# A change to a kernel

A Trainium2 kernel in Tile. Each change is traced through the code before it is run; then its result is given, and at the end why.

## The inputs

From the reference program:

~~~python
D_MODEL = 1024
BATCH = 1
SEQ = 512
DEPTH = 2
N_EVEN = (DEPTH + 1) // 2
N_ODD = DEPTH // 2
ROPE_THETA = 10000.0
NORM_EPS = 1e-6
Q_BLOCK = 128
HG_W = D_MODEL // 2
HGRN_HEAD_DIM = 128
HGRN_HEADS = HG_W // HGRN_HEAD_DIM
HGRN_CHUNK = 64
MLA_NOPE_DIM = 128
MLA_ROPE_DIM = 64
MLA_V_DIM = 128
MLA_HEADS = (D_MODEL - HG_W) // MLA_V_DIM
MLA_Q_LORA = 3 * D_MODEL // 8
MLA_KV_LORA = D_MODEL // 4
MLA_QK_DIM = MLA_NOPE_DIM + MLA_ROPE_DIM
MLA_SCALE = MLA_QK_DIM ** -0.5
AB_SIZES = (HG_W,) * 5 + (MLA_Q_LORA, MLA_KV_LORA, MLA_ROPE_DIM)
AB_IN = sum(AB_SIZES)
AB_SPLITS = tuple(int(s) for s in np.cumsum(AB_SIZES)[:-1])
AB_MIX = HG_W + MLA_HEADS * MLA_V_DIM
DIFF_HEAD_DIM = 64
DIFF_HEADS = D_MODEL // (2 * DIFF_HEAD_DIM)
DIFF_SCALE = DIFF_HEAD_DIM ** -0.5
C_IN = 3 * D_MODEL
FFN_HIDDEN = ((8 * D_MODEL + 3 * 256 - 1) // (3 * 256)) * 256
kernel_name = 'hgrn2_mla_diffattn_hybrid_encoder'
F32 = jnp.float32
_drawn_inputs = setup_inputs
def setup_inputs(seed: int = 0) -> dict:
    key = jax.random.key(seed)
    ks = jax.random.split(key, 22)
    def w(i, shape, fan_in):
        return jax.random.normal(ks[i], shape, F32) * (fan_in ** -0.5)
    def gain(i, shape):
        return 1.0 + 0.02 * jax.random.normal(ks[i], shape, F32)
    return {
        'x': jax.random.normal(ks[0], (BATCH, SEQ, D_MODEL), F32),
        'norm_attn': gain(1, (DEPTH, D_MODEL)),
        'norm_ffn': gain(2, (DEPTH, D_MODEL)),
        'ffn_w_gate': w(3, (DEPTH, D_MODEL, FFN_HIDDEN), D_MODEL),
        'ffn_w_up': w(4, (DEPTH, D_MODEL, FFN_HIDDEN), D_MODEL),
        'ffn_w_down': w(5, (DEPTH, FFN_HIDDEN, D_MODEL), FFN_HIDDEN),
        'ab_w_in': w(6, (N_EVEN, D_MODEL, AB_IN), D_MODEL),
        'hgrn_lower_bound': 0.5 * jax.random.normal(ks[7], (2, N_EVEN + 1, HG_W), F32),
        'hgrn_out_norm': gain(8, (N_EVEN, HG_W)),
        'mla_q_norm': gain(9, (N_EVEN, MLA_Q_LORA)),
        'mla_w_uq': w(10, (N_EVEN, MLA_Q_LORA, MLA_HEADS * MLA_QK_DIM), MLA_Q_LORA),
        'mla_kv_norm': gain(11, (N_EVEN, MLA_KV_LORA)),
        'mla_w_ukv': w(12, (N_EVEN, MLA_KV_LORA, MLA_HEADS * (MLA_NOPE_DIM + MLA_V_DIM)), MLA_KV_LORA),
        'ab_w_out': w(13, (N_EVEN, AB_MIX, D_MODEL), AB_MIX),
        'c_w_in': w(14, (N_ODD, D_MODEL, C_IN), D_MODEL),
        'diff_lambda_q1': 0.1 * jax.random.normal(ks[15], (N_ODD, DIFF_HEAD_DIM), F32),
        'diff_lambda_k1': 0.1 * jax.random.normal(ks[16], (N_ODD, DIFF_HEAD_DIM), F32),
        'diff_lambda_q2': 0.1 * jax.random.normal(ks[17], (N_ODD, DIFF_HEAD_DIM), F32),
        'diff_lambda_k2': 0.1 * jax.random.normal(ks[18], (N_ODD, DIFF_HEAD_DIM), F32),
        'diff_out_norm': gain(19, (N_ODD, 2 * DIFF_HEAD_DIM)),
        'c_w_out': w(20, (N_ODD, D_MODEL, D_MODEL), D_MODEL),
        'final_norm': gain(21, (D_MODEL,)),
    }
def setup_inputs(seed=0):
    import zlib
    import numpy as np
    out = dict(_drawn_inputs(seed))
    spreads = {}
    factors = {'hgrn_out_norm': 34.011,
     'mla_q_norm': 8.0,
     'mla_kv_norm': 8.0,
     'diff_lambda_k2': 3.996,
     'diff_out_norm': 31.93,
     'final_norm': 7.573,
     'norm_ffn': 8.0}
    for name, (base, spread) in spreads.items():
        noise = np.random.default_rng([zlib.crc32(name.encode()), seed]).standard_normal(out[name].shape)
        drawn = base * np.exp(spread * noise) if base else spread * noise
        out[name] = __import__('jax').numpy.asarray(drawn.astype(out[name].dtype))
    for name, factor in factors.items():
        out[name] = (out[name] * factor).astype(out[name].dtype)
    return out
~~~

## The kernel

This version passes the check below. Parts that the changes do not touch are left out, as marked.

~~~python
import math
from contextlib import ExitStack
import numpy as np
import concourse.bass as bass
import concourse.tile as tile
from concourse import mybir
F32 = mybir.dt.float32
F32R = mybir.dt.float32r
U8 = mybir.dt.uint8
AF = mybir.ActivationFunctionType
ALU = mybir.AluOpType
AX = mybir.AxisListType
T = 512
D = 1024
FFN = 2816
NB = 4
EPS = 1e-6
HD = 128
MLA_SCALE = 192 ** -0.5
DIFF_SCALE = 64 ** -0.5
LAMBDA_INIT = 0.8 - 0.6 * math.exp(-0.3)
GROUPS = [(0, 8), (8, 8), (16, 6)]
VA, VF, VO, VQ, VKV, VD, VL = 0, 16, 32, 36, 39, 41, 42
NV = 58
def ap(t, off, dims):
    a = t[:]
    return bass.AP(a.tensor, a.offset + off, [list(a.ap[0])] + [list(d) for d in dims])
# ... lines 28 to 39 left out
    for hp in range(4):
# ... lines 41 to 47 left out
def ffn_plan(l):
    plan = []
    for g0, gn in GROUPS:
# ... lines 51 to 59 left out
    return plan
def drain(gen):
    while True:
        try:
            next(gen)
        except StopIteration as e:
            return e.value
def weave(*threads):
    state = [[0.0, 1.0 / n, g] for g, n in threads]
    while state:
        t = min(state, key=lambda s: s[0])
        try:
            next(t[2])
            t[0] += t[1]
        except StopIteration:
            state.remove(t)
TWO = [(0, 128), (128, 128)]
class Kernel:
    def __init__(self, ctx, tc, ins, out):
        self.tc, self.nc, self.ins, self.out = tc, tc.nc, ins, out
        self.const = ctx.enter_context(tc.tile_pool(name="const", bufs=1))
        self.pool = ctx.enter_context(tc.tile_pool(name="work", bufs=1))
        self.wp = ctx.enter_context(tc.tile_pool(name="weights", bufs=1))
        self.psum = ctx.enter_context(tc.tile_pool(name="psum", bufs=1, space=bass.MemoryType.PSUM))
# ... lines 84 to 95 left out
    def name(self, s):
        self.n += 1
        return f"{s}{self.n}"
    def s2(self, name, dt=F32):
        return self.pool.tile([128, 512], dt, tag="s2", name=self.name(name), bufs=18)
    def s4(self, name, dt=F32):
        return self.pool.tile([128, 2, 512], dt, tag="s4", name=self.name(name), bufs=19)
    def s8(self, name, dt=F32):
        return self.pool.tile([128, 4, 512], dt, tag="s8", name=self.name(name), bufs=6)
    def small(self, name, n, dt=F32):
        return self.pool.tile([128, n], dt, tag=f"small{n}", name=self.name(name), bufs=8)
    def mm(self, name="mm"):
        return self.psum.tile([128, 512], F32, tag="mm", name=self.name(name), bufs=2)
    def at(self, name="at"):
        return self.psum.tile([128, 512], F32, tag="at", name=self.name(name), bufs=6)
    def operand(self, n=8):
        store = {}
        def get(k):
            if k // 2 not in store:
                store[k // 2] = (self.s4("oph", F32R), self.s4("opl", F32R))
            return tuple(t[:, k % 2, :] for t in store[k // 2])
        return get
    def _load(self):
# ... lines 119 to 122 left out
        raw = self.wp.tile([128, 1024], F32, tag="raw", name=self.name("raw"), bufs=2)
# ... lines 124 to 139 left out
    def _split(self):
# ... lines 141 to 145 left out
        _, _, kn, _, cn = self.plan[i]
        n = kn * cn
        raw = self.raws.pop(i)
        hi = self.wp.tile([128, 1024], F32R, tag="whi", name=self.name("whi"), bufs=4)
        lo = self.wp.tile([128, 1024], F32R, tag="wlo", name=self.name("wlo"), bufs=4)
# ... lines 151 to 155 left out
    def weight(self, *key, ahead=2):
        i = self.n_used
        assert self.plan[i] == key, (self.plan[i], key)
        self.n_used += 1
        while self.n_split <= min(i + ahead, len(self.plan) - 1):
            self._split()
        _, _, kn, _, cn = key
        hi, lo = self.splits.pop(i)
        return tuple(t[:, :kn * cn].rearrange("p (k n) -> p k n", k=kn) for t in (hi, lo))
    def mm3(self, ps, lhs, rhs, first, last):
        mm = self.nc.tensor.matmul
        mm(ps, lhsT=lhs[0], rhs=rhs[0], start=first, stop=False)
        mm(ps, lhsT=lhs[0], rhs=rhs[1], start=False, stop=False)
        mm(ps, lhsT=lhs[1], rhs=rhs[0], start=False, stop=last)
    def hi_lo(self, src, hi, lo, scale=None):
        nc = self.nc
        if scale is None:
            nc.scalar.copy(hi, src)
            nc.vector.tensor_sub(lo, src, hi.bitcast(F32))
        else:
            nc.scalar.activation(hi, src, AF.Copy, scale=scale)
            nc.vector.scalar_tensor_tensor(lo, src, scale, hi.bitcast(F32), ALU.mult, ALU.subtract)
    def features(self, w, cols, ks, xop, bank=None):
        outs = [(bank or self.mm)() for _ in TWO]
        k_all = [k for k0, kn in ks for k in range(k0, k0 + kn)]
        for k0, kn in ks:
            wt = self.weight(w, k0, kn, cols, 256)
            for ps, (off, n) in zip(outs, TWO):
                for k in range(k0, k0 + kn):
                    self.mm3(ps[:], tuple(v[:, k - k0, off:off + n] for v in wt), xop(k),
                             k == k_all[0], k == k_all[-1])
                    if (k - k0) % 2 == 1 and not (k == k_all[-1] and ps is outs[-1]):
                        yield
        return outs
    def values(self, w, cols, xop, r):
        V = self.s4("v")
        wt = [self.weight(w, k, 4, cols, 256, ahead=a) for k, a in ((0, 2), (4, 1))]
        for b2 in range(2):
            ps = self.mm()
            for i in range(2):
                b = 2 * b2 + i
                for k in range(8):
                    self.mm3(ps[:, 256 * i:256 * i + 256], tuple(v[:, b * 128:(b + 1) * 128] for v in xop(k)),
                             tuple(v[:, k % 4, :] for v in wt[k // 4]), k == 0, k == 7)
                    if k % 4 == 3 and (i, k) != (1, 7):
                        yield
            for i in range(2):
                b = 2 * b2 + i
                self.nc.scalar.activation(V[:, b2, 256 * i:256 * i + 256], ps[:, 256 * i:256 * i + 256], AF.Copy,
                                          scale=r[:, b:b + 1])
            yield
        return V
    def token_rsqrt(self, ss, n):
        nc = self.nc
        m = self.small("ms", 4)
        nc.vector.tensor_scalar(m[:], ss, 1.0 / n, EPS, ALU.mult, ALU.add)
        r = self.small("rt", 4)
        nc.gpsimd.tensor_tensor(out=r[:], in0=m[:], in1=self.mhalf[:], op=ALU.pow)
        return r
    def spread(self, r):
        nc = self.nc
        ps = self.at("bc")
        for b in range(NB):
            nc.tensor.matmul(ps[:, b * 128:(b + 1) * 128], lhsT=r[:, b:b + 1].broadcast_to([128, 128]),
                             rhs=self.ident, start=True, stop=True)
        R = self.s2("R")
        nc.scalar.copy(R[:], ps[:])
        return R
    def sum_squares(self, sqs):
        nc = self.nc
        ps = self.at("ss")
        for b in range(NB):
            for i, s in enumerate(sqs):
                nc.tensor.matmul(ps[:, b:b + 1], lhsT=s[:, b * 128:(b + 1) * 128], rhs=self.ones[:, 0:1],
                                 start=i == 0, stop=i == len(sqs) - 1)
        return ps[:, 0:NB]
    def rms(self, sqs, n):
        r = self.token_rsqrt(self.sum_squares(sqs), n)
        return r, self.spread(r)
    def square(self, src):
        s = self.s2("sq")
        self.nc.scalar.activation(s[:], src, AF.Square)
        return s
    def back(self, o, scale):
        nc = self.nc
        n = self.s2("on")
        nc.vector.tensor_mul(n[:].rearrange("p (b v) -> p b v", b=NB), o[:].rearrange("p (b v) -> p b v", b=NB),
                             scale[:].unsqueeze(2).broadcast_to([128, NB, 128]))
        ps = self.at("ot")
        for b in range(NB):
            sl = slice(b * 128, (b + 1) * 128)
            nc.tensor.transpose(out=ps[:, sl], in_=n[:, sl], identity=self.ident)
        return ps
    def head_rsqrt(self, o):
        ss = self.small("hss", 4)
        for b in range(NB):
            sl = slice(b * 128, (b + 1) * 128)
            self.nc.scalar.activation(self.junk[:], o[:, sl], AF.Square, accum_out=ss[:, b:b + 1])
        return self.token_rsqrt(ss[:], HD)
    def load_x(self):
        xs = [self.s8("xs"), self.s8("xs")]
        for b in range(NB):
            self.nc.sync.dma_start(ap(xs[b // 2], 1024 * (b % 2), [[1, 1024]]),
                                   self.ins["x"][0, b * 128:(b + 1) * 128, :])
        return xs
    def x_block(self, xs, k):
        ps = self.at("xt")
        for b in range(NB):
            self.nc.tensor.transpose(out=ps[:, b * 128:(b + 1) * 128],
                                     in_=ap(xs[b // 2], 1024 * (b % 2) + 128 * k, [[1, 128]]), identity=self.ident)
        return ps
    def setup(self):
        nc, ins = self.nc, self.ins
        c = self.const
        cst = c.tile([128, 1152], F32, name="cst")
        self.mask = c.tile([128, 7, 128], U8, name="mask")
        self.vec = c.tile([128, NV], F32, name="vec")
        self.junk = c.tile([128, 128], F32, name="junk")
        self.ones = c.tile([128, 4], F32, name="ones")
        self.mhalf = c.tile([128, 4], F32, name="mhalf")
        self.ident, self.cos, self.sin = cst[:, 0:128], cst[:, 128:640], cst[:, 640:1152]
        nc.vector.memset(self.ones[:], 1.0)
        nc.vector.memset(self.mhalf[:], -0.5)
# ... lines 279 to 302 left out
        self.lb = c.tile([128, 2, 4], F32, name="lb")
        self.oml = c.tile([128, 2, 4], F32, name="oml")
        self.omlc = c.tile([128, 2, 4], F32, name="omlc")
        m = c.tile([128, 2, 4], F32, name="lbm")
        e = c.tile([128, 2, 2, 4], F32, name="lbe")
# ... lines 308 to 316 left out
        pr = c.tile([128, 2, 64], F32, name="lampr")
        lv = lam4[:, 0:256].rearrange("p (a b n) -> p a b n", a=2, b=2)
        nc.vector.tensor_mul(pr[:], lv[:, :, 0, :], lv[:, :, 1, :])
        le = c.tile([128, 2], F32, name="lame")
        nc.vector.tensor_reduce(le[:], pr[:], axis=AX.X, op=ALU.add)
        nc.scalar.activation(le[:], le[:], AF.Exp)
        self.neglam = c.tile([128, 1], F32, name="neglam")
        nc.vector.tensor_sub(self.neglam[:], le[:, 1:2], le[:, 0:1])
        nc.vector.tensor_scalar_add(self.neglam[:], self.neglam[:], -LAMBDA_INIT)
        self.dgain = c.tile([128, 1], F32, name="dgain")
        nc.vector.tensor_scalar_mul(self.dgain[:], self.vec[:, VD:VD + 1], 1.0 - LAMBDA_INIT)
        xg = self.operand()
        ss = self.small("ss", 4)
# ... lines 330 to 333 left out
        for k in range(8):
            ps = self.x_block(xs, k)
            self.hi_lo(ps[:], *xg(k), scale=self.vec[:, VA + k:VA + k + 1])
        return xg, self.token_rsqrt(ss[:], D)
    def x(self, k):
        return self.xT[k // 4][:, k % 4, :]
    def reload_x(self):
        xs = self.load_x()
        self.xT = [self.s8("xT"), self.s8("xT")]
        for k in range(8):
            ps = self.x_block(xs, k)
            self.nc.scalar.copy(self.x(k), ps[:])
            yield
    def residual(self, j, ps, gain, xg, acc):
        nc = self.nc
        nc.vector.tensor_add(self.x(j), self.x(j), ps)
        if xg is None:
            return
        self.hi_lo(self.x(j), *xg(j), scale=self.vec[:, gain + j:gain + j + 1])
        s = self.square(self.x(j))
        if len(acc) == 0 or j >= 6:
            acc.append(s)
        else:
            nc.gpsimd.tensor_add(acc[0][:], acc[0][:], s[:])
    def projection(self, w, ks, op, gain=None, xg=None, acc=None):
        for jp in range(4):
            outs = yield from self.features(w, 256 * jp, ks, op)
            for i, ps in enumerate(outs):
                self.residual(2 * jp + i, ps[:], gain, xg, acc)
    def gates(self, p, R, r, xg, st):
        nc = self.nc
        V = yield from self.values("ab_in", 1536 + 256 * p, xg, r)
        st += [dict(F=self.s4("F"), QK=self.s8("QK"), V=V) for _ in range(2)]
        for d, base in ((0, 512), (1, 1024)):
            outs = yield from self.features("ab_in", base + 256 * p, ((0, 4), (4, 4)), xg)
            for i, ps in enumerate(outs):
                h = 2 * p + i
                z = self.s2("z")
                nc.vector.tensor_mul(z[:], ps[:], R[:])
                sp = self.s2("sp")
                nc.scalar.activation(sp[:], z[:], AF.Sigmoid)
                nc.scalar.activation(z[:], z[:], AF.Sigmoid, scale=-1.0)
                f, k = st[i]["F"][:, d, :], st[i]["QK"][:, 3 * d, :]
                nc.vector.tensor_scalar(f, sp[:], self.oml[:, d, h:h + 1], self.lb[:, d, h:h + 1], ALU.mult, ALU.add)
                nc.vector.tensor_scalar_mul(k, z[:], self.omlc[:, d, h:h + 1])
        for nm, base in (("q", 0), ("g", 2048)):
            outs = yield from self.features("ab_in", base + 256 * p, ((0, 4), (4, 4)), xg)
            for i, ps in enumerate(outs):
                z = self.s2("z")
                nc.vector.tensor_mul(z[:], ps[:], R[:])
                s = self.s2(nm)
                nc.scalar.activation(s[:], z[:], AF.Sigmoid)
                nc.gpsimd.tensor_mul(s[:], z[:], s[:])
                st[i][nm] = s
                if nm == "q":
                    nc.vector.tensor_mul(st[i]["QK"][:, 2, :], s[:], st[i]["F"][:, 0, :])
                    nc.vector.tensor_mul(st[i]["QK"][:, 1, :], s[:], st[i]["F"][:, 1, :])
    def hgrn(self, h, st, oa):
        nc = self.nc
        F, QK, V, q, g = (st[n] for n in ("F", "QK", "V", "q", "g"))
        AT = self.s8("AT")
        diag = ap(AT, 0, [[640, 4], [1, 128]])
        kk = self.s2("kk")
        nc.gpsimd.tensor_add(kk[:], QK[:, 0, :], QK[:, 3, :])
        ps = self.at("lv")
# ... lines 399 to 403 left out
        def level(m, kc, qc):
            ps = self.at("lv")
            for b in range(NB):
                sl = slice(b * 128, (b + 1) * 128)
                nc.tensor.matmul(ps[:, sl], lhsT=kc[:, sl], rhs=qc[:, sl], start=True, stop=True)
            mk = self.mask[:, m.bit_length() - 1, :].unsqueeze(1).broadcast_to([128, NB, 128])
            nc.vector.copy_predicated(diag, mk, ps[:].rearrange("p (b t) -> p b t", b=NB))
        m, todo = 1, None
        while m <= 64:
# ... lines 413 to 419 left out
            if todo is not None:
                level(*todo)
            todo = (m, kc, qc)
            m *= 2
            yield
        ps = self.at("lv")
        for b in range(NB):
            ks, qs = (0, 2) if b % 2 == 0 else (3, 1)
            o = b ^ 1
            nc.tensor.matmul(ps[:, b * 128:(b + 1) * 128], lhsT=QK[:, ks, b * 128:(b + 1) * 128],
                             rhs=QK[:, qs, o * 128:(o + 1) * 128], start=True, stop=True)
        self.merge(F, QK, 128)
        level(*todo)
        nc.scalar.copy(ap(AT, 128, [[1280, 2], [384, 2], [1, 128]]),
                       ps[:].rearrange("p (a b t) -> p a b t", a=2, b=2))
        yield
        for half, (ks, qs) in enumerate(((0, 2), (3, 1))):
            ps = self.at("lv")
            t0 = 256 * (1 - half)
            for i in range(2):
                b = 2 * half + i
                nc.tensor.matmul(ps[:, 256 * i:256 * i + 256], lhsT=QK[:, ks, b * 128:(b + 1) * 128],
                                 rhs=QK[:, qs, t0:t0 + 256], start=True, stop=True)
            nc.scalar.copy(AT[:, 2 * half:2 * half + 2, t0:t0 + 256],
                           ps[:].rearrange("p (b t) -> p b t", b=2))
        yield
        po = self.at("o")
        for t in range(NB):
            for s in range(NB):
                c0 = 256 * (s % 2) + 128 * (h % 2)
                nc.tensor.matmul(po[:, t * 128:(t + 1) * 128], lhsT=AT[:, s, t * 128:(t + 1) * 128],
                                 rhs=V[:, s // 2, c0:c0 + 128], start=s == 0, stop=s == NB - 1)
        r = self.head_rsqrt(po)
        yield
        yield
        ps = self.back(po, r)
        o = self.s2("oh")
        nc.vector.scalar_tensor_tensor(o[:], ps[:], self.vec[:, VO + h:VO + h + 1], g[:], ALU.mult, ALU.mult)
        self.hi_lo(o[:], *oa(h))
        yield
    def merge(self, F, QK, m):
        nc = self.nc
        n = 256 // m
        for slot, half, other in ((2, 1, 0), (0, 0, 1)):
            v = ap(QK, 512 * slot + half * m, [[512, 2], [2 * m, n], [1, m]])
            f = ap(F, other * m, [[512, 2], [2 * m, n], [0, m]])
            nc.vector.tensor_mul(v, v, f)
        if m < 128:
            f = ap(F, 0, [[512, 2], [2 * m, n]])
            nc.gpsimd.tensor_mul(f, f, ap(F, m, [[512, 2], [2 * m, n]]))
    def rope(self, src, hi, lo):
        nc = self.nc
        sw = self.s2("sw")
        for i in range(4):
            nc.scalar.dma_start(sw[32 * i:32 * i + 32, :], src[32 * (i ^ 1):32 * (i ^ 1) + 32, :])
        def rest():
            nc.gpsimd.tensor_mul(src[:], src[:], self.cos)
            nc.vector.tensor_mul(sw[:], sw[:], self.sin)
            nc.vector.tensor_add(sw[:], src[:], sw[:])
            self.hi_lo(sw[:], hi, lo)
        return rest
    def later(self, gen, *todo, steps=5):
        i = 0
        while True:
            try:
                next(gen)
            except StopIteration as e:
                value = e.value
                break
            i += 1
            if i == steps:
                for f in todo:
                    f()
            yield
        if i < steps:
            for f in todo:
                f()
        return value
    def softmax(self, ps, scale):
        nc = self.nc
        m = self.small("mx", 1)
        nc.vector.reduce_max(m[:], ps, axis=AX.X)
        nc.vector.tensor_scalar_mul(m[:], m[:], -scale)
        p = self.s2("p")
        l = self.small("l", 1)
        nc.scalar.activation(p[:], ps, AF.Exp, bias=m[:], scale=scale, accum_out=l[:])
        return p, l
    def turned(self, a):
        nc = self.nc
        ps = self.at("pt")
        for s in range(NB):
            nc.tensor.transpose(out=ps[:, s * 128:(s + 1) * 128], in_=a[:, s * 128:(s + 1) * 128], identity=self.ident)
        pt = self.s2("pt")
        nc.scalar.copy(pt[:], ps[:])
        return pt
    def attend(self, pt, V, c0, po, tb):
        for s in range(NB):
            c = 256 * (s % 2) + c0
            self.nc.tensor.matmul(po[:, tb * 128:(tb + 1) * 128], lhsT=pt[:, s * 128:(s + 1) * 128],
                                  rhs=V[:, s // 2, c:c + 128], start=s == 0, stop=s == NB - 1)
    def pipeline(self, units, *stages):
        state = {}
        for i in range(len(units) + stages[-1][0]):
            for delay, stage in reversed(stages):
                if 0 <= i - delay < len(units):
                    u = units[i - delay]
                    state[u] = stage(u, state.get(u))
                    if state[u] is not None:
                        yield
    def latents(self, R, xg, st):
        nc = self.nc
        store = [self.s4("lat", F32R) for _ in range(5)]
        parts = [(t[:, 0, :], t[:, 1, :]) for t in store]
        sqs = []
        def evac(i, ps):
            z = self.s2("z")
            nc.vector.tensor_mul(z[:], ps[:], R[:])
            sqs.append(self.square(z[:]))
            self.hi_lo(z[:], *parts[i], scale=self.vec[:, VQ + i:VQ + i + 1])
        full = ((0, 4), (4, 4))
        o0 = yield from self.features("ab_in", 2560, full, xg)
        evac(0, o0[0])
        evac(1, o0[1])
        o1 = yield from self.features("ab_in", 2816, full, xg)
        evac(2, o1[0])
        evac(3, o1[1])
        pkv, pkr = yield from self.features("ab_in", 3072, full, xg)
        _, Rq = self.rms(sqs[0:3], 384)
        evac(4, pkv)
        kz = self.s2("kz")
        nc.vector.tensor_mul(kz[:], pkr[:], R[:])
        kr = self.s4("kr", F32R)
        todo = [self.rope(kz, kr[:, 0, :], kr[:, 1, :])]
        st["kr"] = kr
        wq = [self.weight("uq", k, 1, 0, 768, ahead=a) for k, a in ((0, 2), (1, 1), (2, 0))]
        st["qr"], st["qn"] = [], []
        for p in range(2):
            ps = self.mm()
            for k in range(3):
                self.mm3(ps[:], tuple(w[:, 0, 512 + 128 * p:640 + 128 * p] for w in wq[k]), parts[k], k == 0, k == 2)
            z = self.s2("z")
            nc.vector.tensor_mul(z[:], ps[:], Rq[:])
            t = self.s4("qr", F32R)
            todo.append(self.rope(z, t[:, 0, :], t[:, 1, :]))
            st["qr"].append(t)
            yield
        r_kv, Rkv = self.rms(sqs[3:5], 256)
        for h in range(4):
            ps = self.mm()
            for k in range(3):
                self.mm3(ps[:], tuple(w[:, 0, 128 * h:128 * h + 128] for w in wq[k]), parts[k], k == 0, k == 2)
            z = self.s2("z")
            nc.vector.tensor_mul(z[:], ps[:], Rq[:])
            t = self.s4("qn", F32R)
            self.hi_lo(z[:], t[:, 0, :], t[:, 1, :])
            st["qn"].append(t)
            if todo:
                todo.pop(0)()
            yield
        wkv = [self.weight("ukv", k, 1, 0, 1024, ahead=a) for k, a in ((0, 1), (1, 1))]
        st["V"] = [self.s4("v"), self.s4("v")]
        for b in range(NB):
            ps = self.mm()
            for k in range(2):
                wv = tuple(w[:, 0, :].rearrange("p (h c) -> p h c", h=4)[:, :, 128:256] for w in wkv[k])
                xv = tuple(v[:, b * 128:(b + 1) * 128] for v in parts[3 + k])
                self.mm3(ps[:], xv, wv, k == 0, k == 1)
            for p in range(2):
                nc.scalar.activation(st["V"][p][:, b // 2, 256 * (b % 2):256 * (b % 2) + 256],
                                     ps[:, 256 * p:256 * p + 256], AF.Copy, scale=r_kv[:, b:b + 1])
            yield
        st["kn"] = []
        for h in range(4):
            ps = self.mm()
            for k in range(2):
                self.mm3(ps[:], tuple(w[:, 0, 256 * h:256 * h + 128] for w in wkv[k]), parts[3 + k], k == 0, k == 1)
            z = self.s2("z")
            nc.vector.tensor_mul(z[:], ps[:], Rkv[:])
            t = self.s4("kn", F32R)
            self.hi_lo(z[:], t[:, 0, :], t[:, 1, :])
            st["kn"].append(t)
            yield
    def mla_heads(self, st, op):
        nc = self.nc
        heads = {}
        def score(u, _):
            h, tb = u
            kr, qr, qn, kn = st["kr"], st["qr"][h // 2], st["qn"][h], st["kn"][h]
            rs = slice(64 * (h % 2), 64 * (h % 2) + 64)
            if tb == 0:
                heads[h] = self.small("ls", 4)
            sl = slice(tb * 128, (tb + 1) * 128)
            ps = self.at("sc")
            self.mm3(ps[:], (qn[:, 0, sl], qn[:, 1, sl]), (kn[:, 0, :], kn[:, 1, :]), True, False)
            self.mm3(ps[:], (qr[rs, 0, sl], qr[rs, 1, sl]), (kr[rs, 0, :], kr[rs, 1, :]), False, True)
            p, l = self.softmax(ps[:], MLA_SCALE)
            nc.vector.reciprocal(heads[h][:, tb:tb + 1], l[:])
            return p
        def turn(u, p):
            return self.turned(p)
        def values(u, pt):
            h, tb = u
            if tb == 0:
                self.po = self.at("o")
            self.attend(pt, st["V"][h // 2], 128 * (h % 2), self.po, tb)
            return self.po
        def end(u, po):
            h, tb = u
            if tb < NB - 1:
                return None
            ps = self.back(po, heads[h])
            self.hi_lo(ps[:], *op(4 + h))
            return po
        return self.pipeline([(h, tb) for h in range(4) for tb in range(NB)], (0, score), (2, turn), (3, values), (4, end))
    def ffn_hidden(self, l, g0, gn, xg, stats):
        nc = self.nc
        hop = self.operand()
        full = ((0, 4), (4, 4))
        for b in range(0, gn, 2):
            pg = yield from self.features(f"gate{l}", 128 * (g0 + b), full, xg)
            if self.R is None:
                self.R = self.rms(stats, D)[1]
            R = self.R
            zs = []
            for i in range(2):
                z = self.s2("z")
                nc.vector.tensor_mul(z[:], pg[i][:], R[:])
                nc.scalar.activation(z[:], z[:], AF.Silu)
                zs.append(z)
            pu = yield from self.features(f"up{l}", 128 * (g0 + b), full, xg, self.at)
            for i in range(2):
                u = self.s2("u")
                nc.vector.tensor_mul(u[:], pu[i][:], R[:])
                nc.vector.tensor_mul(u[:], u[:], zs[i][:])
                self.hi_lo(u[:], *hop(b + i))
        return hop
    def ffn0(self, xg, stats):
        acc, new = [], None
        self.R = None
        for g0, gn in GROUPS:
            h = drain(self.ffn_hidden(0, g0, gn, xg, stats))
            if g0 + gn == FFN // 128:
                new = self.operand()
            ks = [(g0 + k, min(4, gn - k)) for k in range(0, gn, 4)]
            drain(self.projection("down0", ks, lambda k: h(k - g0), VA + 8, new, acc))
        return new, acc
    def ffn1(self, xg, stats):
        nc = self.nc
        self.R = None
        xt = None
        for gi, (g0, gn) in enumerate(GROUPS):
            h = drain(self.ffn_hidden(1, g0, gn, xg, stats))
            if xt is None:
                xt = [self.s8("xt"), self.s8("xt")]
# ... lines 674 to 676 left out
                def tok(b, c0=0, n=1024):
                    return ap(xt[b // 2], 1024 * (b % 2) + c0, [[1, n]])
# ... lines 679 to 685 left out
            for ch in range(2):
                final = gi == len(GROUPS) - 1
                if not final or ch == 0:
# ... lines 689 to 697 left out
                    continue
                ws = [self.weight("down1", g0 + k0, 2, 512 * ch, 512) for k0 in range(0, gn, 2)]
                for b in range(NB):
                    ss = self.small("fss", 2)
                    j0 = self.s2("junk")
                    nc.scalar.activation(j0[:], tok(b, 0, 512), AF.Square, accum_out=ss[:, 0:1])
                    ps = self.mm()
                    for k in range(gn):
# ... lines 706 to 708 left out
                    j1 = self.s2("junk")
                    nc.scalar.activation(j1[:], tok(b, 512, 512), AF.Square, accum_out=ss[:, 1:2])
                    m = self.small("fm", 1)
                    nc.vector.tensor_add(m[:], ss[:, 0:1], ss[:, 1:2])
                    nc.vector.tensor_scalar(m[:], m[:], 1.0 / D, EPS, ALU.mult, ALU.add)
                    r = self.small("fr", 1)
                    nc.gpsimd.tensor_tensor(out=r[:], in0=m[:], in1=self.mhalf[:, 0:1], op=ALU.pow)
                    nc.vector.scalar_tensor_tensor(tok(b), tok(b), r[:], gain, ALU.mult, ALU.mult)
                    nc.sync.dma_start(self.out[0, b * 128:(b + 1) * 128, :], tok(b))
    def diff_inputs(self, hp, xg, stats, st):
        nc = self.nc
        st += [dict(qk=self.s8("qk", F32R)) for _ in range(2)]
        todo = []
        for j, base in enumerate((0, 1024)):
            outs = yield from self.later(self.features("c_in", base + 256 * hp, ((0, 4), (4, 4)), xg), *todo)
            if self.R is None:
                self.r, self.R = self.rms(stats, D)
            todo = []
            for i, ps in enumerate(outs):
                z = self.s2("z")
                nc.vector.tensor_mul(z[:], ps[:], self.R[:])
                qk = st[i]["qk"]
                todo.append(self.rope(z, qk[:, 2 * j, :], qk[:, 2 * j + 1, :]))
        st[0]["V"] = st[1]["V"] = yield from self.later(self.values("c_in", 2048 + 256 * hp, xg, self.r), *todo, steps=4)
    def diff_heads(self, hp, sts, op):
        nc = self.nc
        def score(u, _):
            i, tb = u
            qk = sts[i]["qk"]
            sl = slice(tb * 128, (tb + 1) * 128)
            pss = [self.at("sc"), self.at("sc")]
            for (a, b), first, last in (((0, 2), True, False), ((0, 3), False, False), ((1, 2), False, True)):
                for c in range(2):
                    rs = slice(64 * c, 64 * c + 64)
                    nc.tensor.matmul(pss[c][:], lhsT=qk[rs, a, sl], rhs=qk[rs, b, :], start=first, stop=last)
            (p1, l1), (p2, l2) = (self.softmax(ps[:], DIFF_SCALE) for ps in pss)
            nc.vector.reciprocal(l1[:], l1[:])
            nc.vector.reciprocal(l2[:], l2[:])
            nc.vector.tensor_scalar(p2[:], p2[:], l2[:], self.neglam[:], ALU.mult, ALU.mult)
            nc.vector.scalar_tensor_tensor(p1[:], p1[:], l1[:], p2[:], ALU.mult, ALU.add)
            return p1
        def turn(u, p):
            return self.turned(p)
        def values(u, pt):
            i, tb = u
            if tb == 0:
                self.po = self.at("o")
            self.attend(pt, sts[i]["V"], 128 * i, self.po, tb)
            if tb < NB - 1:
                return self.po
            return self.po, self.head_rsqrt(self.po)
        def end(u, s):
            i, tb = u
            if tb < NB - 1:
                return None
            ps = self.back(*s)
            self.hi_lo(ps[:], *op(2 * hp + i), scale=self.dgain[:])
            return s
        return self.pipeline([(i, tb) for i in range(2) for tb in range(NB)], (0, score), (2, turn), (3, values), (4, end))
    def chain(self, *gens):
        for g in gens:
            yield from g
    def layer0(self, xg, r):
        R = self.spread(r)
        op = self.operand()
        heads, lat = [], {}
        s0, s1 = [], []
        drain(self.gates(0, R, r, xg, s0))
        weave((self.gates(1, R, r, xg, s1), 40), (self.hgrn(0, s0[0], op), 13), (self.hgrn(1, s0[1], op), 13))
        weave((self.latents(R, xg, lat), 38), (self.hgrn(2, s1[0], op), 13), (self.hgrn(3, s1[1], op), 13))
        weave((self.mla_heads(lat, op), 52),
              (self.chain(self.reload_x(), self.projection("ab_out", [(0, 4)], op)), 26))
        new, acc = self.operand(), []
        drain(self.projection("ab_out", [(4, 4)], op, VF, new, acc))
        return new, acc
    def layer1(self, xg, stats):
        self.R = None
        op = self.operand()
        st = [[] for _ in range(4)]
        drain(self.diff_inputs(0, xg, stats, st[0]))
        for hp in range(4):
            heads = self.diff_heads(hp, st[hp], op)
            if hp < 3:
                weave((self.diff_inputs(hp + 1, xg, stats, st[hp + 1]), 24), (heads, 26))
            else:
                weave((self.projection("c_out", [(0, 4), (4, 2)], op), 30), (heads, 26))
        new, acc = self.operand(), []
        drain(self.projection("c_out", [(6, 2)], op, VF + 8, new, acc))
        return new, acc
    def run(self):
        xg, r = self.setup()
        xg, stats = self.layer0(xg, r)
        xg, stats = self.ffn0(xg, stats)
        xg, stats = self.layer1(xg, stats)
        self.ffn1(xg, stats)
def tables():
    inv = (1.0 / (np.float32(10000.0) ** (np.arange(0, 64, 2, dtype=np.float32) / np.float32(64)))).astype(np.float32)
    ang = np.arange(T, dtype=np.float32)[:, None] * inv[None, :]
    cos, sin = np.cos(ang).astype(np.float32), np.sin(ang).astype(np.float32)
    p = np.arange(128)
    sign = np.where(p % 64 < 32, -1.0, 1.0).astype(np.float32)
    x = p[:, None] ^ p[None, :]
    masks = [((x >= m) & (x < 2 * m)).astype(np.float32) for m in (1, 2, 4, 8, 16, 32, 64)]
    table = [np.eye(128, dtype=np.float32), cos[:, p % 32].T, sign[:, None] * sin[:, p % 32].T] + masks
    return np.ascontiguousarray(np.concatenate(table, axis=1))
def hybrid_encoder(tc, ins, out):
    with ExitStack() as ctx:
        Kernel(ctx, tc, ins, out).run()
_INS = ['x', 'norm_attn', 'norm_ffn', 'ffn_w_gate', 'ffn_w_up', 'ffn_w_down', 'ab_w_in', 'hgrn_lower_bound',
# ... lines 818 to 820 left out
_OUTS = [((1, 512, 1024), 'float32')]
def kernel(**inputs):
# ... lines 823 to 831 left out
    for name, a in given.items():
        arrays[f"in_{name}_dram"] = a
        args[name] = nc.dram_tensor(f"in_{name}_dram", a.shape, _mybir.dt.from_np(a.dtype), kind="ExternalInput").ap()
    outs = []
    for i, (shape, dtype) in enumerate(_OUTS):
        dt = _mybir.dt.from_np(_np.dtype(dtype))
        outs.append(nc.dram_tensor(f"out_{i}_dram", shape, dt, kind="ExternalOutput").ap())
# ... lines 839 to 844 left out
~~~

## The check

Each version is built for the chip and then run in the instruction-level simulator with its race detector on. The run must end, and the outputs must be finite and agree with the reference within bounds. A version can fail by a data race, a semaphore race, a deadlock, NaN or inf, wrong values, a read of memory that it has not written, or a refusal by the build. The simulator fills memory that was never written with NaN and refuses most reads of bytes that still belong to an earlier tile. Tile gives a tile its slot at its first write; tiles of one tag take their slots in the order in which the code first writes them, while other ready work may be reordered; a deadlock over slots is found when the kernel is built.

## Change 1, to the kernel above

~~~diff
--- before.py
+++ after.py
@@ -230,28 +230,28 @@
                                  start=i == 0, stop=i == len(sqs) - 1)
         return ps[:, 0:NB]
     def rms(self, sqs, n):
-        r = self.token_rsqrt(self.sum_squares(sqs), n)
-        return r, self.spread(r)
+        return self.token_rsqrt(self.sum_squares(sqs), n)
     def square(self, src):
         s = self.s2("sq")
         self.nc.scalar.activation(s[:], src, AF.Square)
         return s
-    def back(self, o, scale):
-        nc = self.nc
+    def scaled(self, o, scale):
         n = self.s2("on")
-        nc.vector.tensor_mul(n[:].rearrange("p (b v) -> p b v", b=NB), o[:].rearrange("p (b v) -> p b v", b=NB),
-                             scale[:].unsqueeze(2).broadcast_to([128, NB, 128]))
+        self.nc.vector.tensor_mul(n[:].rearrange("p (b v) -> p b v", b=NB), o[:].rearrange("p (b v) -> p b v", b=NB),
+                                  scale[:].unsqueeze(2).broadcast_to([128, NB, 128]))
+        return n
+    def back(self, n):
         ps = self.at("ot")
         for b in range(NB):
             sl = slice(b * 128, (b + 1) * 128)
-            nc.tensor.transpose(out=ps[:, sl], in_=n[:, sl], identity=self.ident)
+            self.nc.tensor.transpose(out=ps[:, sl], in_=n[:, sl], identity=self.ident)
         return ps
-    def head_rsqrt(self, o):
+    def head_squares(self, o):
         ss = self.small("hss", 4)
         for b in range(NB):
             sl = slice(b * 128, (b + 1) * 128)
             self.nc.scalar.activation(self.junk[:], o[:, sl], AF.Square, accum_out=ss[:, b:b + 1])
-        return self.token_rsqrt(ss[:], HD)
+        return ss
     def load_x(self):
         xs = [self.s8("xs"), self.s8("xs")]
         for b in range(NB):
@@ -363,6 +363,9 @@
     def gates(self, p, R, r, xg, st):
         nc = self.nc
         V = yield from self.values("ab_in", 1536 + 256 * p, xg, r)
+        if not R:
+            R.append(self.spread(r))
+        R, = R
         st += [dict(F=self.s4("F"), QK=self.s8("QK"), V=V) for _ in range(2)]
         for d, base in ((0, 512), (1, 1024)):
             outs = yield from self.features("ab_in", base + 256 * p, ((0, 4), (4, 4)), xg)
@@ -449,10 +452,10 @@
                 c0 = 256 * (s % 2) + 128 * (h % 2)
                 nc.tensor.matmul(po[:, t * 128:(t + 1) * 128], lhsT=AT[:, s, t * 128:(t + 1) * 128],
                                  rhs=V[:, s // 2, c0:c0 + 128], start=s == 0, stop=s == NB - 1)
-        r = self.head_rsqrt(po)
+        n = self.scaled(po, self.token_rsqrt(self.head_squares(po)[:], HD))
         yield
         yield
-        ps = self.back(po, r)
+        ps = self.back(n)
         o = self.s2("oh")
         nc.vector.scalar_tensor_tensor(o[:], ps[:], self.vec[:, VO + h:VO + h + 1], g[:], ALU.mult, ALU.mult)
         self.hi_lo(o[:], *oa(h))
@@ -495,15 +498,14 @@
             for f in todo:
                 f()
         return value
-    def softmax(self, ps, scale):
+    def softmax(self, ps, scale, l):
         nc = self.nc
         m = self.small("mx", 1)
         nc.vector.reduce_max(m[:], ps, axis=AX.X)
         nc.vector.tensor_scalar_mul(m[:], m[:], -scale)
         p = self.s2("p")
-        l = self.small("l", 1)
-        nc.scalar.activation(p[:], ps, AF.Exp, bias=m[:], scale=scale, accum_out=l[:])
-        return p, l
+        nc.scalar.activation(p[:], ps, AF.Exp, bias=m[:], scale=scale, accum_out=l)
+        return p
     def turned(self, a):
         nc = self.nc
         ps = self.at("pt")
@@ -543,8 +545,9 @@
         o1 = yield from self.features("ab_in", 2816, full, xg)
         evac(2, o1[0])
         evac(3, o1[1])
-        pkv, pkr = yield from self.features("ab_in", 3072, full, xg)
-        _, Rq = self.rms(sqs[0:3], 384)
+        rs = []
+        pkv, pkr = yield from self.later(self.features("ab_in", 3072, full, xg),
+                                         lambda: rs.append(self.rms(sqs[0:3], 384)), steps=4)
         evac(4, pkv)
         kz = self.s2("kz")
         nc.vector.tensor_mul(kz[:], pkr[:], R[:])
@@ -557,13 +560,16 @@
             ps = self.mm()
             for k in range(3):
                 self.mm3(ps[:], tuple(w[:, 0, 512 + 128 * p:640 + 128 * p] for w in wq[k]), parts[k], k == 0, k == 2)
+            if p == 0:
+                Rq = self.spread(rs[0])
+            else:
+                r_kv = self.rms(sqs[3:5], 256)
             z = self.s2("z")
             nc.vector.tensor_mul(z[:], ps[:], Rq[:])
             t = self.s4("qr", F32R)
             todo.append(self.rope(z, t[:, 0, :], t[:, 1, :]))
             st["qr"].append(t)
             yield
-        r_kv, Rkv = self.rms(sqs[3:5], 256)
         for h in range(4):
             ps = self.mm()
             for k in range(3):
@@ -575,6 +581,8 @@
             st["qn"].append(t)
             if todo:
                 todo.pop(0)()
+            if h == 3:
+                Rkv = self.spread(r_kv)
             yield
         wkv = [self.weight("ukv", k, 1, 0, 1024, ahead=a) for k, a in ((0, 1), (1, 1))]
         st["V"] = [self.s4("v"), self.s4("v")]
@@ -612,8 +620,9 @@
             ps = self.at("sc")
             self.mm3(ps[:], (qn[:, 0, sl], qn[:, 1, sl]), (kn[:, 0, :], kn[:, 1, :]), True, False)
             self.mm3(ps[:], (qr[rs, 0, sl], qr[rs, 1, sl]), (kr[rs, 0, :], kr[rs, 1, :]), False, True)
-            p, l = self.softmax(ps[:], MLA_SCALE)
-            nc.vector.reciprocal(heads[h][:, tb:tb + 1], l[:])
+            l = heads[h][:, tb:tb + 1]
+            p = self.softmax(ps[:], MLA_SCALE, l)
+            nc.vector.reciprocal(l, l)
             return p
         def turn(u, p):
             return self.turned(p)
@@ -622,23 +631,27 @@
             if tb == 0:
                 self.po = self.at("o")
             self.attend(pt, st["V"][h // 2], 128 * (h % 2), self.po, tb)
-            return self.po
-        def end(u, po):
+            return self.scaled(self.po, heads[h]) if tb == NB - 1 else self.po
+        def end(u, n):
             h, tb = u
             if tb < NB - 1:
                 return None
-            ps = self.back(po, heads[h])
+            ps = self.back(n)
             self.hi_lo(ps[:], *op(4 + h))
-            return po
-        return self.pipeline([(h, tb) for h in range(4) for tb in range(NB)], (0, score), (2, turn), (3, values), (4, end))
+            return n
+        return self.pipeline([(h, tb) for h in range(4) for tb in range(NB)], (0, score), (2, turn), (3, values), (5, end))
     def ffn_hidden(self, l, g0, gn, xg, stats):
         nc = self.nc
         hop = self.operand()
         full = ((0, 4), (4, 4))
         for b in range(0, gn, 2):
-            pg = yield from self.features(f"gate{l}", 128 * (g0 + b), full, xg)
+            gate = self.features(f"gate{l}", 128 * (g0 + b), full, xg)
             if self.R is None:
-                self.R = self.rms(stats, D)[1]
+                rs = []
+                pg = yield from self.later(gate, lambda: rs.append(self.rms(stats, D)), steps=5)
+                self.R = self.spread(rs[0])
+            else:
+                pg = yield from gate
             R = self.R
             zs = []
             for i in range(2):
@@ -719,10 +732,12 @@
         nc = self.nc
         st += [dict(qk=self.s8("qk", F32R)) for _ in range(2)]
         todo = []
+        if self.R is None:
+            todo.append(lambda: setattr(self, "r", self.rms(stats, D)))
         for j, base in enumerate((0, 1024)):
             outs = yield from self.later(self.features("c_in", base + 256 * hp, ((0, 4), (4, 4)), xg), *todo)
             if self.R is None:
-                self.r, self.R = self.rms(stats, D)
+                self.R = self.spread(self.r)
             todo = []
             for i, ps in enumerate(outs):
                 z = self.s2("z")
@@ -730,52 +745,66 @@
                 qk = st[i]["qk"]
                 todo.append(self.rope(z, qk[:, 2 * j, :], qk[:, 2 * j + 1, :]))
         st[0]["V"] = st[1]["V"] = yield from self.later(self.values("c_in", 2048 + 256 * hp, xg, self.r), *todo, steps=4)
-    def diff_heads(self, hp, sts, op):
-        nc = self.nc
+    def diff_heads(self, sts, op, need):
+        nc = self.nc
+        ls, pos = {}, {}
         def score(u, _):
-            i, tb = u
-            qk = sts[i]["qk"]
+            h, tb = u
+            if tb == 0:
+                need(h // 2)
+                ls[h] = self.small("ls", 4)
+            qk = sts[h // 2][h % 2]["qk"]
             sl = slice(tb * 128, (tb + 1) * 128)
             pss = [self.at("sc"), self.at("sc")]
             for (a, b), first, last in (((0, 2), True, False), ((0, 3), False, False), ((1, 2), False, True)):
                 for c in range(2):
                     rs = slice(64 * c, 64 * c + 64)
                     nc.tensor.matmul(pss[c][:], lhsT=qk[rs, a, sl], rhs=qk[rs, b, :], start=first, stop=last)
-            (p1, l1), (p2, l2) = (self.softmax(ps[:], DIFF_SCALE) for ps in pss)
-            nc.vector.reciprocal(l1[:], l1[:])
+            l1, l2 = ls[h][:, tb:tb + 1], self.small("l", 1)
+            p1 = self.softmax(pss[0][:], DIFF_SCALE, l1)
+            p2 = self.softmax(pss[1][:], DIFF_SCALE, l2[:])
             nc.vector.reciprocal(l2[:], l2[:])
-            nc.vector.tensor_scalar(p2[:], p2[:], l2[:], self.neglam[:], ALU.mult, ALU.mult)
-            nc.vector.scalar_tensor_tensor(p1[:], p1[:], l1[:], p2[:], ALU.mult, ALU.add)
+            nc.vector.tensor_scalar(l2[:], l2[:], l1, self.neglam[:], ALU.mult, ALU.mult)
+            nc.vector.scalar_tensor_tensor(p1[:], p2[:], l2[:], p1[:], ALU.mult, ALU.add)
             return p1
         def turn(u, p):
             return self.turned(p)
         def values(u, pt):
-            i, tb = u
+            h, tb = u
             if tb == 0:
-                self.po = self.at("o")
-            self.attend(pt, sts[i]["V"], 128 * i, self.po, tb)
+                pos[h] = self.at("o")
+            po = pos[h]
+            self.attend(pt, sts[h // 2][h % 2]["V"], 128 * (h % 2), po, tb)
             if tb < NB - 1:
-                return self.po
-            return self.po, self.head_rsqrt(self.po)
-        def end(u, s):
-            i, tb = u
+                return po
+            ss, l = self.head_squares(po), ls[h]
+            nc.vector.reciprocal(l[:], l[:])
+            nc.vector.tensor_mul(ss[:], ss[:], l[:])
+            nc.vector.tensor_mul(ss[:], ss[:], l[:])
+            r = self.token_rsqrt(ss[:], HD)
+            nc.vector.tensor_mul(r[:], r[:], l[:])
+            return self.scaled(po, r)
+        def end(u, n):
+            h, tb = u
             if tb < NB - 1:
                 return None
-            ps = self.back(*s)
-            self.hi_lo(ps[:], *op(2 * hp + i), scale=self.dgain[:])
-            return s
-        return self.pipeline([(i, tb) for i in range(2) for tb in range(NB)], (0, score), (2, turn), (3, values), (4, end))
+            ps = self.back(n)
+            self.hi_lo(ps[:], *op(h), scale=self.dgain[:])
+            self.ended.append(h)
+            return n
+        return self.pipeline([(h, tb) for h in range(8) for tb in range(NB)],
+                             (0, score), (2, turn), (3, values), (5, end))
     def chain(self, *gens):
         for g in gens:
             yield from g
     def layer0(self, xg, r):
-        R = self.spread(r)
+        R = []
         op = self.operand()
-        heads, lat = [], {}
+        lat = {}
         s0, s1 = [], []
         drain(self.gates(0, R, r, xg, s0))
         weave((self.gates(1, R, r, xg, s1), 40), (self.hgrn(0, s0[0], op), 13), (self.hgrn(1, s0[1], op), 13))
-        weave((self.latents(R, xg, lat), 38), (self.hgrn(2, s1[0], op), 13), (self.hgrn(3, s1[1], op), 13))
+        weave((self.latents(R[0], xg, lat), 38), (self.hgrn(2, s1[0], op), 13), (self.hgrn(3, s1[1], op), 13))
         weave((self.mla_heads(lat, op), 52),
               (self.chain(self.reload_x(), self.projection("ab_out", [(0, 4)], op)), 26))
         new, acc = self.operand(), []
@@ -785,13 +814,22 @@
         self.R = None
         op = self.operand()
         st = [[] for _ in range(4)]
-        drain(self.diff_inputs(0, xg, stats, st[0]))
-        for hp in range(4):
-            heads = self.diff_heads(hp, st[hp], op)
-            if hp < 3:
-                weave((self.diff_inputs(hp + 1, xg, stats, st[hp + 1]), 24), (heads, 26))
-            else:
-                weave((self.projection("c_out", [(0, 4), (4, 2)], op), 30), (heads, 26))
+        done = []
+        def inputs():
+            for hp in range(4):
+                yield from self.diff_inputs(hp, xg, stats, st[hp])
+                done.append(hp)
+            while len(self.ended) < 6:
+                next(heads)
+            yield from self.projection("c_out", [(0, 4), (4, 2)], op)
+        work = inputs()
+        def need(hp):
+            while hp not in done:
+                next(work)
+        need(0)
+        self.ended = []
+        heads = self.diff_heads(st, op, need)
+        weave((work, 3 * 22 + 28), (heads, 32 * 3 + 8))
         new, acc = self.operand(), []
         drain(self.projection("c_out", [(6, 2)], op, VF + 8, new, acc))
         return new, acc
~~~

### Trace

1. Hunks in diff order.
   - `rms` returns only the token vector; callers now call `spread` (one `at` bank, one `s2` tile).
   - `back` splits into `scaled` (`s2` tile "on") and `back` (`at` bank "ot"); `head_rsqrt` becomes `head_squares`.
   - `gates` takes `R` as a list, filled after `values`.
   - `hgrn` scales before its two yields.
   - `softmax` takes `l` from its caller.
   - `latents`: query rms moves inside the third `features`; `Rq`, `r_kv` and `Rkv` move.
   - `mla_heads`: row sums go into `heads[h]`; end delay 5.
   - `ffn_hidden` and `diff_inputs`: rms runs inside `features`, spread after it.
   - `diff_heads`: one pipeline over 8 heads, with new normalisation algebra.
   - `layer0` passes the list; `layer1` has mutually driving generators `work` and `heads`.

2. Names. `rms` is called in `latents`, `ffn_hidden` and `diff_inputs`, and every printed call takes one result. `back` has three callers, each passing the scaled tile. `softmax` has two, both passing an AP. `R, = R` in `gates` rebinds a local only, so the list survives; the second `gates` finds it filled, and `R[0]` is read after `drain(self.gates(0, ...))`. The left-out lines of `latents` and `ffn1` are not judged.

3. Does every deferred rms run before its result is read? `features` with two groups of four yields 2·2·2 − 1 = 7 times. `steps=4` and `steps=5` both fall below 7, so the lambda runs inside. In `latents`, `evac(0)` to `evac(3)` have filled `sqs[0:3]`. `rs[0]` is spread at `p == 0` ahead of `Rq[:]`. `r_kv` is made at `p == 1`, after `evac(4)` gives `sqs` five entries. `Rkv` is made at `h == 3`, before the kn loop. In `diff_inputs` the lambda sets `self.r` at step 5 of the first feature pass, then `self.R = self.spread(self.r)`; `layer1` sets `self.R = None` beforehand. All are written first.

4. Do the inserted matmuls disturb the open accumulations? `sum_squares` writes an `at` bank while `features` holds `mm` banks. The Trainium skill's PSUM page makes a starting matmul clear bits only in its own 2 KiB bank, so the open sums stay. Bank order between engines is Tile's.

5. Can `heads` be re-entered? `need` calls `next(work)` from inside `heads`, and `inputs` calls `next(heads)` from inside `work`. If `need(3)` had to finish the last inputs, `work` would reach `next(heads)` while `heads` is executing, and Python would raise. The counts decide.
   - One `diff_inputs` yields 7 + 7 + 8 = 22 times (`values`: 4 per `b2`). `need(0)` makes 23 calls and stops at the first yield of inputs 1. Counting calls from there, the 22nd completes inputs 1, the 44th inputs 2, the 66th inputs 3.
   - Weights in `weave`: work 1/94, heads 1/104.
   - `need(1)` is at i = 8: earlier yields 8 scores + 7 turns + 6 values + 1 end = 22, key 22/104 = 0.2115. Work has made calls with keys 0..19 over 94, so 20. `need(1)` makes two more, lands in inputs 2, and never reaches the `while`.
   - `need(2)` at i = 16: 16 + 15 + 14 + 3 = 48, key 0.4615. Work keys up to 43 give 44 calls, plus 2 is 46; 44 suffice.
   - `need(3)` at i = 24: 24 + 23 + 22 + 5 = 74, key 0.7115. The 66th call is weave's 64th, key 63/94 = 0.6702, which comes earlier.
   So the `while` is entered from `weave`, with `heads` suspended.

6. Inside that `while`: head 5 ends at i = 28, on heads call 28 + 26 + 25 + 5 + 1 = 85. Total head yields are 32·3 + 8 = 104, so no exhaustion. `need(3)` is met on the way because `done.append(hp)` precedes the loop. `self.ended` is set before `heads` is created, and the cell `heads` is assigned before `work` gets there.
   `projection("c_out", [(0, 4), (4, 2)], op)` reads op 0..5, all six ended. `(6, 2)` is drained after the weave. Weight order stays c_in for hp 0..3, then c_out.

7. Slots in tag `s8`, 6 buffers: two `xT`, plus two `qk` per hp. With hp 0 and 1 live all six are taken. hp 2's first write is `rest` at step 5 of j = 1, the 12th yield: work call 33, key about 0.32. Scores of heads 0 and 1 (units 0..7) precede i = 8, key 0.21, so their release depends on nothing later. hp 3: call 55, key 52/94 = 0.553; unit 15's score precedes key 0.46. No cycle.

8. Tag `s4`, 19 buffers, in layer 1: xg 8, op up to 6 while xg lives, V at most 3, making 17. Later op 8 and new 8 make 16, with V gone by the final drain. In the MLA phase kr 1, qr 2, qn 4, kn 4, v 2, hgrn's op 4, plus one op pair come to 19; the next pair waits for head 0's dead qn and kn, already read. The later end only postpones those writes.

9. Tag `s2`, 18 buffers: in layer 1, p1 up to 3, p2 1, pt 2, on 1, R 1, z and sw 4, about 12. In hgrn "on" lives two yields longer, after kk and the level tiles are done, while earlier rms frees squares sooner; the left-out loop bars an exact total.
   `small4`, 8 buffers: `self.r`, two `ls`, ss, ms, rt: 6. `small1` holds mx, mx, l2 per score. `at`, 6 banks: po is now released by `scaled` rather than held to `end`, so pressure falls.

10. Is the partly written `ls` read too early? Column tb is written by `accum_out=l1`; `tensor_scalar` reads that column only. The whole-tile `reciprocal(l[:], l[:])` is in `values` at tb = 3, i = 4h + 6, after scores 4h..4h + 3. In MLA, `reciprocal(l, l)` works by column and `scaled` reads at tb = 3. All four columns are written.

11. Algebra. l2 becomes neglam·l1/l2, and p1 becomes e1 + e2·neglam·l1/l2, which is l1 times the old p1. Hence po = l1·o with tokens on partitions and block tb in columns, matching `l[:, tb]`. ss·(1/l1)² gives the sum of o², so EPS applies as before; r·(1/l1)·po = r·o. `neglam` already carries the sign. l1 lies between 1 and 512, so no overflow.

12. Operands. `tensor_scalar` takes two F32 [128,1] scalars; the VectorE page asks only that they share a dtype. `scalar_tensor_tensor(p1, p2, l2, p1)` writes over in1 at equal addresses. `scaled` has one PSUM input. GpSimd's `pow` stays on SBUF tiles. Nothing illegal appears.

13. Pipeline with end delay 5: `range(len(units) + stages[-1][0])` reaches the last end. `state[u]` holds the scaled tile from `values`; MLA's single `self.po` is replaced at i = 4h + 7, after `scaled` at 4h + 6.

14. Weighing: no fault survives. The riskiest new access is the mutual driving of `work` and `heads`, closed by the key 0.6702 < 0.7115 and by `done.append(hp)` before the loop. Next is the `qk` slot reuse, closed by step 7. Forecast: the version should pass, with the unseen hgrn and weight lines the remaining uncertainty.

Verdict before the run: it passes the check (chance of passing: 85 in 100).

### Result

The version passed the check.

## Why change 1 passed

A near version read memory that it had not written, or went out of bounds:

~~~text
RuntimeError: Attempt to read data for sbuf tensor oph1328_7379 (id: 1001) accessed memory that's potentially conflicting with
  - oph860_4937 (line 102, 
~~~

From that version to this one:

~~~diff
--- before.py
+++ after.py
@@ -791,4 +791,5 @@
             ps = self.back(n)
             self.hi_lo(ps[:], *op(h), scale=self.dgain[:])
+            self.ended.append(h)
             return n
         return self.pipeline([(h, tb) for h in range(8) for tb in range(NB)],
@@ -819,4 +820,6 @@
                 yield from self.diff_inputs(hp, xg, stats, st[hp])
                 done.append(hp)
+            while len(self.ended) < 6:
+                next(heads)
             yield from self.projection("c_out", [(0, 4), (4, 2)], op)
         work = inputs()
@@ -825,5 +828,7 @@
                 next(work)
         need(0)
-        weave((work, 3 * 22 + 24), (self.diff_heads(st, op, need), 32 * 3 + 8 + 6))
+        self.ended = []
+        heads = self.diff_heads(st, op, need)
+        weave((work, 3 * 22 + 28), (heads, 32 * 3 + 8))
         new, acc = self.operand(), []
         drain(self.projection("c_out", [(6, 2)], op, VF + 8, new, acc))
~~~

The weakest place is the merged `layer1`: `projection("c_out", [(0, 4), (4, 2)], op)` reads `op(0)` to `op(5)`, which `end` writes from another generator. `operand.get` returns a tile whether or not it has been written, and Tile follows the code's order, so a read traced before its write is never made to wait for it.

`while len(self.ended) < 6: next(heads)` fixes the order. When `work` reaches it, at weave key 63/94 = 0.6702, `heads` has made 70 calls and four heads have ended. Head 5 ends on call 85, so the loop makes about 15 calls. `self.ended.append(h)` comes after the `hi_lo` into `op(h)`, so all six blocks are written first. `done.append(hp)` comes before the loop, so `need(3)` never drives `work` from inside itself.

The near version had no such loop and wove 90 against 110. By count its projection reads `k = 5` after about 80 of the 85 head calls needed. Head 4 has then given the pair its slot, but head 5's half still holds an earlier tile's bytes. The message fits: a read of an `oph` tile that conflicts with an older `oph`. That it is `op(5)` is likely, since the message does not give the index.

On a chip. No chip run of this version is shown, and a pass in the simulator leaves that open.

The trace in hindsight. The forecast was right, and step 6 decided it: the projection's six blocks are ended before it reads them. Step 5 adds that the loop is entered only from `weave`, with `heads` suspended, so `next(heads)` does not re-enter `heads`. Recounted, its figures hold: 22 yields per input set, `need` at 22, 48 and 74 head yields, key 63/94, head 5 on call 85 of 104.

One sentence of the trace is false: step 2 speaks of left-out lines of `latents`, but `latents` is printed in full, and only `ffn1` has lines left out. The verdict does not rest on it.

Step 9 could not total hgrn's `s2` tiles because lines are left out. The simulator pass settles that doubt and the slot orders of steps 7 and 8 for this build. No named fault remained.

To carry over. When a generator that reads blocks is woven with the one that writes them, and the getter hands out unwritten tiles, find the line that forces every write to be traced before its read. Weave weights alone do not do it; count the yields, also to see that two generators driving each other never re-enter.
